# A change to a kernel

A Trainium2 kernel in raw Bass. Each change is traced through the code before it is run; then its result is given, and at the end why.

## The inputs

From the reference program:

~~~python
D_MODEL = 1024
BATCH = 1
SEQ = 512
DEPTH = 1
MLA_HEADS = 8
MLA_Q_LORA = 256
MLA_KV_LORA = 128
MLA_NOPE = 64
MLA_ROPE = 32
MLA_V = 64
MLA_QK = MLA_NOPE + MLA_ROPE
MLA_WIDTH = MLA_HEADS * MLA_V
ROPE_THETA = 10000.0
FOX_HEADS = 8
FOX_HEAD_DIM = 64
FOX_WIDTH = FOX_HEADS * FOX_HEAD_DIM
Q_BLOCK = 128
IN_SPLIT_SIZES = (MLA_Q_LORA, MLA_KV_LORA, MLA_ROPE, FOX_WIDTH, FOX_WIDTH, FOX_WIDTH, FOX_HEADS, D_MODEL, D_MODEL)
IN_COLS = MLA_Q_LORA + MLA_KV_LORA + MLA_ROPE + 3 * FOX_WIDTH + FOX_HEADS + 2 * D_MODEL
N_EXPERTS = 64
N_GROUPS = 8
TOPK_GROUPS = 4
TOP_K = 6
D_EXPERT = 256
D_SHARED = 256
ROUTED_SCALE = 2.5
EXPERT_BLOCK = 128
N_MOD = 6
NORM_EPS = 1e-6
NEG_INF = -1e30
HEAD_DIM = 64
H_NSA = 4
H_DIL = 6
H_SB = 6
DIL_PAIRS = ((128, 1), (512, 4), (2048, 16))
N_DIL_GROUPS = len(DIL_PAIRS)
H_PER_DIL = H_DIL // N_DIL_GROUPS
CMP_LEN = 32
CMP_STRIDE = 16
CMP_HIDDEN = 128
SEL_BLOCK = 64
SEL_TOPK = 16
WIN_NSA = 512
D_FF = 4 * D_MODEL
RMS_EPS = 1e-6
def setup_inputs(seed=0):
    out = dict(first_inputs(seed))
    for name, value in second_inputs(seed + 1).items():
        if name != "x":
            out[name + "_2"] = value
    return out
def setup_inputs(seed=0):
    import zlib
    import numpy as np
    out = dict(_drawn_inputs(seed))
    spreads = {}
    factors = {'g_mix_norm': 3.141,
     'g_q_lat': 8.0,
     'g_kv_lat': 6.682,
     'norm_mix_2': 4.624,
     'norm_mlp_2': 3.387,
     'qk_gain_nsa_2': 8.0,
     'qk_gain_dil_2': 8.0,
     'cmp_pe_2': 2.871}
    for name, (base, spread) in spreads.items():
        noise = np.random.default_rng([zlib.crc32(name.encode()), seed]).standard_normal(out[name].shape)
        drawn = base * np.exp(spread * noise) if base else spread * noise
        out[name] = jnp.asarray(drawn.astype(out[name].dtype))
    for name, factor in factors.items():
        out[name] = (out[name] * factor).astype(out[name].dtype)
    return out
~~~

## The kernel

This version passes the check below. Parts that the changes do not touch are left out, as marked.

~~~python
from contextlib import ExitStack, contextmanager
import concourse.bass as bass
from concourse import mybir
F32 = mybir.dt.float32
F32R = mybir.dt.float32r
BF16 = mybir.dt.bfloat16
I32 = mybir.dt.int32
U32 = mybir.dt.uint32
ACT = mybir.ActivationFunctionType
ALU = mybir.AluOpType
AX = mybir.AxisListType
P = 128
S = 512
NT = S // P
D = 1024
KD = D // P
EPS = 1e-6
NEG = -1e30
H1 = 8
Q_LORA, KV_LORA, ROPE, NOPE, DH = 256, 128, 32, 64, 64
# ... lines 21 to 23 left out
E = 64
NG = 8
TOPG = 4
TOPK = 6
# ... lines 28 to 30 left out
H_NSA, H_DIL, H_SB = 4, 6, 6
# ... lines 32 to 36 left out
        self.eng, self.sem, self.base, self.n = eng, sem, 0, 0
# ... lines 38 to 43 left out
        self.nc, self.ctx, self.stage_sems = nc, ctx, []
    def sem(self, name):
        self.stage_sems.append(self.nc.alloc_semaphore(name))
        return self.stage_sems[-1]
# ... lines 48 to 54 left out
    def sb(self, name, shape, dt=F32, ctx=None):
        return (ctx or self.ctx).enter_context(self.nc.sbuf_tensor(name, shape, dt))
    def dram(self, name, shape, dt=F32):
        return self.nc.dram_tensor(name, shape, dt).ap()
def bcast_rows(row, n):
    return row.broadcast_to([P, n])
def split_product(nc, out, left, right, start, stop):
    for i, (a, b) in enumerate(((0, 0), (0, 1), (1, 0))):
        mm = nc.tensor.matmul(out, left[a], right[b], start=start and i == 0, stop=stop and i == 2)
    return mm
def low_part(nc, dst, x, high):
    return nc.vector.tensor_tensor(dst, x, high.bitcast(F32), ALU.subtract)
def keep_busy(g, products, bank):
    for _ in range(products):
        g.nc.tensor.matmul(g.ps[:, bank, 0:P], g.ident[:], g.ident[:], start=True, stop=True)
class EarlyRaw:
    def __init__(self, g, name, ctx, kt=4):
# ... lines 72 to 80 left out
    def __init__(self, g, name, ctx, early, kt=4):
# ... lines 82 to 131 left out
def parts_of(cols, k, c0=0, c1=S):
    return [cols[:, a, k, c0:c1] for a in range(2)]
# ... lines 134 to 144 left out
        gain = g.sb("mix1_gain", [P, D], ctx=st)
        stat = g.sb("mix1_stat", [P, 3, NT], ctx=st)
        h = w[:, 0].rearrange("p k n -> p (k n)").rearrange("p (t d) -> p t d", t=NT)
        junk = g.mod[:, 2 * D:6 * D].rearrange("p (t d) -> p t d", t=NT)
# ... lines 149 to 154 left out
        s_gain = g.sem("mix1_gain_loaded")
# ... lines 156 to 159 left out
        s_sq = g.sem("mix1_squares_summed")
        s_ms = g.sem("mix1_mean_square_ready")
        s_h = g.sem("mix1_h_halves_ready")
        s_turn = g.sem("mix1_turned")
        s_hi = g.sem("mix1_high_ready")
# ... lines 165 to 194 left out
            def turn(half, t):
                pe.wait_ge(s_h, NT * half + t + 1)
                for k in range(4):
                    c = (4 * half + k) * P
                    tr = nc.tensor.transpose(turned_bank(half, t)[:, k * P:k * P + P], h[:, t, c:c + P], g.ident[:])
                tr.then_inc(s_turn, 1)
# ... lines 201 to 277 left out
        self.g, self.io, self.name = g, io, name
        self.slabs = range(first, first + count * self.WIDTH, self.WIDTH)
    def reserve(self, st, place=None):
# ... lines 281 to 289 left out
        link = Chain(pool, self.s_acc)
# ... lines 291 to 307 left out
def norm_stage(g, name, gain, hT, scale=None, shift=None, h_dram=None, out_x=None, fetch=None):
    nc = g.nc
    with g.stage() as st:
        h = g.x if out_x else g.sb(name + "_h", [P, NT, D], ctx=st)
        junk = g.sb(name + "_junk", [P, NT, D], ctx=st) if out_x else h
        gain_sb = g.sb(name + "_gain", [P, D], ctx=st)
        stat = g.sb(name + "_stat", [P, 3, NT], ctx=st)
        s_gain = g.sem(name + "_gain_loaded")
        s_sq = g.sem(name + "_squares_summed")
        s_ms = g.sem(name + "_mean_square_ready")
        s_h = g.sem(name + "_h_ready")
        s_t = g.sem(name + "_turned")
        s_hi = g.sem(name + "_high_ready")
# ... lines 321 to 347 left out
        def _(dve):
# ... lines 349 to 356 left out
            for t in range(NT):
                ins = nc.vector.scalar_tensor_tensor(h[:, t, :], g.x[:, t, :], stat[:, 1, t:t + 1], gain_sb[:],
                                                     ALU.mult, ALU.mult)
                if shift is not None:
                    link(ins)
                    ins = nc.vector.tensor_tensor(h[:, t, :], h[:, t, :], shift, ALU.add)
# ... lines 363 to 369 left out
        if not out_x:
            @block.tensor
            def _(pe):
                for t in range(NT):
                    pe.wait_ge(s_h, t + 1)
                    for half in range(2):
                        for k in range(4):
                            c = (4 * half + k) * P
                            tr = nc.tensor.transpose(g.ps[:, 2 * t + half, k * P:k * P + P], h[:, t, c:c + P], g.ident[:])
                        tr.then_inc(s_t, 1)
def front1_stage(g, io, hT, t1, early, fetch):
    nc = g.nc
    MLA_SCALE = 96 ** -0.5
    LAT = Q_LORA + KV_LORA
# ... lines 384 to 386 left out
    with g.stage() as st:
# ... lines 388 to 393 left out
        stat = g.sb("lat_stat", [P, 3, 2 * NT], ctx=st)
# ... lines 395 to 404 left out
        small = wide[:, 0:KD * 96].rearrange("p (k c) -> p k c", k=KD)
        junk = wide[:, NT * S:NT * S + NT * LAT].rearrange("p (t c) -> p t c", t=NT)
# ... lines 407 to 422 left out
        s_sq = g.sem("latent_squares")
        s_ms = g.sem("latent_mean_square")
# ... lines 425 to 509 left out
        def _(pool):
            pool.dma_start(small[:, :, 0:32], w_in[:, :, C_FL:C_FL + 32]).then_inc(s_small, 16)
            pool.dma_start(small[:, :, 32:64], w_in[:, :, C_KR:C_KR + 32]).then_inc(s_small, 16)
            pool.dma_start(small[:, :, 64:80], w_in[:, :, C_KR + 16:C_KR + 32]).then_inc(s_small, 16)
            pool.dma_start(small[:, :, 80:96], w_in[:, :, C_KR:C_KR + 16]).then_inc(s_small, 16)
# ... lines 515 to 517 left out
        def _(pe):
# ... lines 519 to 548 left out
            for k in range(3):
                pe.wait_ge(*done(1, k))
                for t in range(NT):
                    tr = nc.tensor.transpose(g.ps[:, 4 + k, t * P:t * P + P], lat[:, t, k * P:k * P + P], g.ident[:])
                tr.then_inc(s_t, 1)
# ... lines 554 to 576 left out
        def _(act):
            def high(q):
                w.high(act, 0, q, s_ps, 4, slabs[q // 2][2])
            def evacuate_slab(s):
                for t in range(2):
                    act.wait_ge(s_ps, 8 * s + 4 + t + 1)
                    evacuate(nc.scalar.copy, s, t).then_inc(s_act, 1)
# ... lines 584 to 590 left out
            for t in range(NT):
                nc.scalar.activation(junk[:, t, 0:Q_LORA], lat[:, t, 0:Q_LORA], ACT.Square, accum_out=stat[:, 0, t:t + 1])
                nc.scalar.activation(junk[:, t, Q_LORA:LAT], lat[:, t, Q_LORA:LAT], ACT.Square,
                                     accum_out=stat[:, 0, NT + t:NT + t + 1]).then_inc(s_sq, 1)
            act.wait_ge(s_ms, 1)
            nc.scalar.activation(stat[:, 2, :], stat[:, 1, :], ACT.Sqrt).then_inc(s_sq, 1)
# ... lines 597 to 616 left out
            for m in range(4):
                act.wait_ge(s_up, 8 + m + 1)
                nc.scalar.copy(qk[:, 1, m, :], g.ps[:, m, :]).then_inc(s_ua, 1)
        @block.vector
        def _(dve):
# ... lines 622 to 632 left out
            v.tensor_copy(smallp[:, 0], small).then_inc(s_smallp, 1)
            dve.wait_ge(s_smallp, 1)
            low_part(nc, smallp[:, 1], small, smallp[:, 0]).then_inc(s_smallp, 1)
# ... lines 636 to 639 left out
            dve.wait_ge(s_sq, NT)
            link(v.tensor_scalar(stat[:, 1, 0:NT], stat[:, 0, 0:NT], 1.0 / Q_LORA, EPS, ALU.mult, ALU.add))
            v.tensor_scalar(stat[:, 1, NT:2 * NT], stat[:, 0, NT:2 * NT], 1.0 / KV_LORA, EPS, ALU.mult, ALU.add).then_inc(s_ms, 1)
# ... lines 643 to 660 left out
            dve.wait_ge(s_sq, NT + 1)
# ... lines 662 to 697 left out
def mix1_stage(g, io, hT, t1, space, s_raw):
    nc = g.nc
    UNITS = 2 * H1 * NT
    LT, LV, U0 = 5, 7, 2
    GATES = 2 * D // P
# ... lines 703 to 719 left out
    with g.stage() as st:
        parts = g.sb("mix_parts", [P, 2, 2, 4, 2 * P], F32R, ctx=st)
        gate = g.sb("gate_cols", [P, GATES, S], ctx=st)
        oT = g.sb("o1T", [P, 2, 2 * 4, S], F32R, ctx=st)
        p = g.sb("mix_p", [P, 6, S], ctx=st)
        stats = g.sb("mix_stats", [P, 3, UNITS], ctx=st)
        beside = ModRest(g, io, "modw_second", 2 * D + MOD_EARLY * ModRest.WIDTH, 4 * D // ModRest.WIDTH - MOD_EARLY)
        beside.reserve(st, gate[:, GATES - 4:GATES, :].rearrange("p a s -> p (a s)").rearrange(
            "p (i k n) -> p i k n", i=2, k=KD))
        qk = g.mod[0:96, 0:4 * S].rearrange("p (a i s) -> p a i s", a=2, i=2)
        raw = space[:, 0].rearrange("p k n -> p (k n)").rearrange("p (i k n) -> p i k n", i=2, k=4)
        pt = space[:, 1].rearrange("p k n -> p (k n)").rearrange("p (i b s) -> p i b s", i=4, b=NT)
        s_hi = g.sem("m1_weights_high_ready")
        s_lo = g.sem("m1_weights_low_ready")
        s_gc = g.sem("m1_gate_chunk_done")
# ... lines 735 to 740 stand in the diff
        s_s = g.sem("m1_scores_ready")
        s_m = g.sem("m1_max_ready")
        s_e = g.sem("m1_exponentials_ready")
# ... lines 744 to 775 left out
        def _(sp):
            w_in = io["w_in"][0].rearrange("(k p) n -> p k n", p=P)
            def load(q):
                kind, i = SLABS[q]
                if q >= 2:
                    sp.wait_ge(s_hi, q - 1)
                    sp.wait_ge(s_lo, q - 1)
# ... lines 783 to 790 left out
            def fetch(h):
                if h >= 2:
                    sp.wait_ge(s_s, NT * (h - 1))
# ... lines 794 to 796 left out
                              (1, 0, NOPE, t1["kn_dram"][n * NOPE:(n + 1) * NOPE]), (1, NOPE, ROPE, t1["kpe_dram"])]
                else:
                    pieces = [(0, 0, DH, t1["fq_dram"][n * DH:(n + 1) * DH]), (0, DH, 2, t1["fqa_dram"][n]),
# ... lines 800 to 805 stand in the diff
                for q in range(2, len(SLABS)):
                    if q - 2 < len(ITEMS) // 2 and k == slab_split(q - 2) + 1:
                        load(q)
                if k > U0 and (k - U0) % NT == 0 and (k - U0) // NT + 1 < 2 * H1:
                    fetch((k - U0) // NT + 1)
            for q in range(len(ITEMS) // 2 + 2, len(SLABS)):
                load(q)
        @block.gpsimd
        def _(pool):
            beside.run(pool)
        @block.tensor
        def _(pe):
            def slab_ready(q):
                pe.wait_ge(s_hi, q + 1)
                pe.wait_ge(s_lo, q + 1)
            def column_tile(q, a, out, right, first, last):
                for j in range(4):
                    mm = split_product(nc, out, [parts[:, q % 2, s, j, a * P:a * P + P] for s in range(2)], right(j),
                                       first and j == 0, last and j == 3)
                return mm
            def dense(n):
# ... lines 827 to 834 left out
                else:
# ... lines 836 to 839 left out
                    column_tile(n // 2, i % 2, g.ps[:, 5, :], lambda j: parts_of(oT, j), True, True).then_inc(s_ma, 1)
            def mod_sum(i):
# ... lines 842 to 847 left out
                nc.tensor.matmul(g.ps[:, 5, :], g.ones[:], g.mod[:, c:c + 512], start=True, stop=True).then_inc(s_mp, 1)
            def soft_scores(u):
                h, t = head(u)
                n = (t + 1) * P
                rows = 96 if h < H1 else DH + 2
# ... lines 853 to 857 left out
                nc.tensor.matmul(g.ps[:, u % 2, t * P:n], g.identb[:], g.mask[:, 0, 384:512], start=False, stop=True).then_inc(s_s, 1)
            def soft_turn(u):
# ... lines 860 to 862 left out
                for b in range(u % NT + 1):
                    tr = nc.tensor.transpose(g.ps[:, 2, b * P:b * P + P], p[:, u % 6, b * P:b * P + P], g.ident[:])
                tr.then_inc(s_t, 1)
# ... lines 866 to 876 left out
            def fox_products():
                for j in range(KD):
# ... lines 879 to 886 left out
                    column_tile(q, j % 2, g.ps[:, 6 + j % 2, :], lambda i: parts_of(oT, 4 + i), True, True).then_inc(s_fx, 1)
            def out_products():
                for k in range(KD):
# ... lines 890 to 893 left out
                    for b in range(8):
                        t, n = b % NT, b // NT
                        if k == 0 and b == 0:
                            pe.wait_ge(s_e, UNITS)
                            pe.wait_ge(s_c, UNITS)
# ... lines 899 to 921 left out
        def _(act):
            def high(q):
# ... lines 924 to 927 left out
                nc.scalar.copy(parts[:, q % 2, 0], raw[:, q % 2]).then_inc(s_hi, 1)
            def gate_tanh(i):
                act.wait_ge(s_gc, gates_ready(i))
                nc.scalar.activation(gate[:, i, :], g.ps[:, 6 + i % 2, :], ACT.Tanh, scale=0.5).then_inc(s_ge, 1)
            def soft_exp(u):
# ... lines 933 to 936 left out
                nc.scalar.activation(p[:, u % 6, 0:n], scores(u), ACT.Exp, bias=stats[:, 0, u:u + 1],
                                     accum_out=stats[:, 1, u:u + 1]).then_inc(s_e, 1)
            def soft_copy(u):
# ... lines 940 to 943 left out
                nc.scalar.copy(pt[:, u % 4, 0:n, :], g.ps[:, 2, 0:n * P].rearrange("p (b s) -> p b s", s=P)).then_inc(s_c, 1)
            def mod_copy(i):
                c = 2 * D + 512 * i
                act.wait_ge(s_mp, i + 1)
                nc.scalar.copy(g.mod[:, c:c + 512], g.ps[:, 5, :]).then_inc(s_md, 1)
            def store_pair(n):
                act.wait_ge(s_o, 2 * NT * (n + 1))
                nc.scalar.copy(oT[:, 0, n, :], g.ps[:, 3 + n % 2, :]).then_inc(s_oh, 1)
            def merged_high(j):
                act.wait_ge(s_mr, j + 1)
                nc.scalar.copy(hT[:, 0, j, :], gate[:, j, :]).then_inc(s_mh, 1)
            high(0)
            high(1)
            for k in range(SLOTS):
# ... lines 958 to 961 left out
                for i in range(GATES):
                    if k == ITEM_SLOT[item_of("gate", gates_ready(i) - 1)]:
# ... lines 964 to 969 left out
                if k - U0 - LV >= 0 and (k - U0 - LV) % (2 * NT) == 2 * NT - 1 and k - U0 - LV < UNITS:
                    store_pair((k - U0 - LV) // (2 * NT))
            late = [q for q in range(2, len(SLABS)) if slab_split(q) >= SLOTS]
            for j in range(KD):
                if j % 2 == 1 and late and SLABS[late[0] - 2][0] == "fox":
                    high(late.pop(0))
# ... lines 976 to 981 stand in the diff
            def low(q):
                dve.wait_ge(s_hi, q + 1)
                low_part(nc, parts[:, q % 2, 1], raw[:, q % 2], parts[:, q % 2, 0]).then_inc(s_lo, 1)
            def soft_max(u):
                dve.wait_ge(s_s, u + 1)
                v.tensor_reduce(stats[:, 0, u:u + 1], scores(u), AX.X, ALU.max, negate=True).then_inc(s_m, 1)
            def scale(u):
                rows = p[:, u % 6, 0:(u % NT + 1) * P]
                dve.wait_ge(s_e, u + 1)
                v.reciprocal(stats[:, 2, u:u + 1], stats[:, 1, u:u + 1]).then_inc(s_ri, 1)
                dve.wait_ge(s_ri, u + 1)
                v.tensor_scalar(rows, rows, stats[:, 2, u:u + 1], None, ALU.mult).then_inc(s_f, 1)
            def gate_mla(j):
                dve.wait_ge(s_ma, j + 1)
                dve.wait_ge(s_ge, j + 1)
                v.scalar_tensor_tensor(gate[:, j, :], gate[:, j, :], 1.0, g.ps[:, 5, :], ALU.add, ALU.mult).then_inc(s_mg, 1)
            def store_low(n):
                dve.wait_ge(s_oh, n + 1)
                low_part(nc, oT[:, 1, n, :], g.ps[:, 3 + n % 2, :], oT[:, 0, n, :]).then_inc(s_ol, 1)
            def merge(j):
                dve.wait_ge(s_fx, j + 1)
                dve.wait_ge(s_ge, GATES)
                v.scalar_tensor_tensor(gate[:, KD + j, :], gate[:, KD + j, :], 1.0, g.ps[:, 6 + j % 2, :], ALU.add,
# ... lines 1005 to 1007 left out
                v.tensor_tensor(gate[:, j, :], gate[:, j, :], gate[:, KD + j, :], ALU.add).then_inc(s_mr, 1)
            def merged_low(j):
                dve.wait_ge(s_mh, j + 1)
                low_part(nc, hT[:, 1, j, :], gate[:, j, :], hT[:, 0, j, :]).then_inc(s_ml, 1)
            def add_out(b):
                t, n = b % NT, b // NT
                x, part = g.x[:, t, n * 512:n * 512 + 512], gate[:, b, :]
                dve.wait_ge(s_op, KD - 1 + b + 1)
# ... lines 1016 to 1022 stand in the diff
                if 0 <= k - U0 - 1 < UNITS:
                    scale(k - U0 - 1)
                for q in range(2, len(SLABS)):
                    if k == slab_split(q) + 1:
                        low(q)
                if 0 <= k - U0 < UNITS:
# ... lines 1029 to 1032 left out
                if k - U0 - LV >= 0 and (k - U0 - LV) % (2 * NT) == 2 * NT - 1 and k - U0 - LV < UNITS:
# ... lines 1034 to 1055 left out
def block1_mixer(g, io, dbg):
    nc = g.nc
    with ExitStack() as a:
# ... lines 1059 to 1064 left out
        s_mix = [nc.alloc_semaphore(f"m1_weights_loaded{i}") for i in range(2)]
        t1["v_fox"] = g.sb("v_fox", [P, NT, HW], ctx=a)
        t1["v_mla"] = g.sb("v_mla", [P, NT, HW], ctx=a)
        hT = g.sb("h1T", [P, 2, KD, S], F32R, ctx=a)
# ... lines 1069 to 1078 left out
def ffn_front_stage(g, io, hT, swp, r):
    nc = g.nc
    NB = BLOCKS + 4
    PAD = 8 * S
    DOWN_BANK = [0, 2, 4, 6, 1, 3, 5, 7]
    HID_BANK = [1, 3, 5, 7]
    LIST_BANK = 6
# ... lines 1086 to 1097 stand in the diff
        gi = g.sb("group_index", [P, NT, 8], U32, ctx=st)
        gf = g.sb("group_index_f", [P, NT, 8], ctx=st)
        same = g.sb("group_same", [P, NT, NG, TOPG], ctx=st)
        keep = g.sb("group_keep", [P, NT, NG], ctx=st)
        ei = g.sb("expert_index", [P, NT, 8], U32, ctx=st)
        ef = g.sb("expert_index_f", [P, NT * TOPK], ctx=st)
        oh = g.sb("onehot", [P, NT * TOPK, E], ctx=st)
        A = g.sb("assigned", [P, NT + 1, E], ctx=st)
        cnt = g.sb("counts", [P, 5, E], ctx=st)
        row = g.sb("expert_row", [P, NT, E], ctx=st)
# ... lines 1108 to 1111 left out
        be = g.sb("block_expert", [P, E + 2], ctx=st)
        lists = g.sb("row_lists", [P, NB], I32, ctx=st)
        lists_f = g.sb("row_lists_f", [P, NB], ctx=st)
        h = raw[:, 0, 0:2, :].rearrange("p a n -> p (a n)").rearrange("p (t d) -> p t d", t=NT)
        w = raw[:, 0, 2, 0:KD * E].rearrange("p (k n) -> p k n", k=KD)
        tmp = raw[:, 0, 2, KD * E:KD * E + NT * TOPK * E].rearrange("p (a e) -> p a e", e=E)
        sw = raw[:, 1]
# ... lines 1119 to 1131 stand in the diff
        s_turn = g.sem("ffn_turned")
        s_hi = g.sem("ffn_high_ready")
        s_lo = g.sem("ffn_low_ready")
        s_hst = g.sem("ffn_h_stored")
# ... lines 1136 to 1138 left out
        s_sp = g.sem("shared_product_ready")
        s_sg = g.sem("shared_sigmoid")
        s_hid = g.sem("shared_hidden_ready")
        s_hh = g.sem("shared_hidden_high_ready")
        s_hl = g.sem("shared_hidden_low_ready")
        s_dn = g.sem("shared_down_ready")
        s_wr = g.sem("wrouter_loaded")
        s_wp = g.sem("wrouter_parts_ready")
        s_ld = g.sem("route_loads")
        s_rt = g.sem("router_product_ready")
        s_sc = g.sem("scores_ready")
# ... lines 1150 to 1157 left out
        s_tl = g.sem("tile_listed")
        s_list = g.sem("row_lists_ready")
        s_be = g.sem("block_experts_ready")
        s_bes = g.sem("block_experts_stored")
# ... lines 1162 to 1168 stand in the diff
                sp.dma_start(sw[:, i, :].rearrange("p (k n) -> p k n", k=(KD, KD, 2)[i]),
                             io[key][0].rearrange("(k p) n -> p k n", p=P)).then_inc(s_sw[i], 16)
            for t in range(NT):
                sp.wait_ge(s_h, t + 1)
# ... lines 1173 to 1179 left out
            sp.wait_ge(s_wp, 2)
# ... lines 1181 to 1197 left out
        def _(pe):
            def turn(t):
                pe.wait_ge(s_h, t + 1)
                for half in range(2):
                    for k in range(4):
# ... lines 1203 to 1215 stand in the diff
                for k in range(KD):
                    c = k * F + (m % 2) * P
                    mm = split_product(nc, g.ps[:, HID_BANK[m], :], [swp[:, m // 2, a, c:c + P] for a in range(2)],
                                       parts_of(hT, k), k == 0, k == KD - 1)
                mm.then_inc(s_sp, 1)
            def list_rows(t):
                pe.wait_ge(s_hot, t + 1)
                pe.wait_ge(s_code, t + 1)
                for k in range(TOPK):
                    mm = nc.tensor.matmul(g.ps[:, LIST_BANK, 0:2 * NB], rows_hot[:, t % 2, k, :],
                                          coded[:, t % 2, k].rearrange("p c b -> p (c b)"),
# ... lines 1227 to 1245 stand in the diff
            for ahead in range(1, NT + 1):
                mm = nc.tensor.matmul(g.ps[:, 0, ahead * E:(NT + 1) * E], sums[:, 1, :],
                                      Ar[:, 0:NT + 1 - ahead, :].rearrange("p t e -> p (t e)"), start=False, stop=ahead == NT)
# ... lines 1249 to 1251 left out
            keep_busy(g, 8, 4)
            for t in range(NT):
                list_rows(t)
            keep_busy(g, 10, 4)
# ... lines 1256 to 1258 left out
            pe.wait_ge(s_hh, 2)
            pe.wait_ge(s_hl, 2)
            for c in range(8):
# ... lines 1262 to 1264 left out
                for k in range(2):
                    col = k * D + n * 512
                    mm = split_product(nc, g.ps[:, DOWN_BANK[c], :], parts_of(hidp, k, t * P, t * P + P),
# ... lines 1268 to 1270 left out
        def _(act):
            def shared_high(i):
                act.wait_ge(s_sw[i], 16)
# ... lines 1274 to 1281 stand in the diff
            for b in range(2 * NT):
                act.wait_ge(s_turn, b + 1)
# ... lines 1284 to 1292 stand in the diff
            for m in range(2):
                act.wait_ge(s_sp, m + 1)
                nc.scalar.activation(hid[:, m, :], g.ps[:, HID_BANK[m], :], ACT.Sigmoid).then_inc(s_sg, 1)
            shared_high(2)
            for t in range(NT):
                act.wait_ge(s_hot, t + 1)
                if t >= 2:
                    act.wait_ge(s_tl, t - 1)
                nc.scalar.mul(coded[:, t % 2, :, 0, :], blocks[:, t % 2], g.iota[:, P:P + 1])
                for k in range(TOPK):
                    ins = nc.scalar.mul(coded[:, t % 2, k, 1, :], blocks[:, t % 2, k, :], float(P * t + S * k - PAD))
# ... lines 1304 to 1310 stand in the diff
                n = c % 2 * 512
                nc.scalar.copy(shared[:, c // 2, n:n + 512], g.ps[:, DOWN_BANK[c], :])
        @block.vector
        def _(dve):
            v = nc.vector
            link = Chain(dve, s_dve)
            def shared_low(i):
                dve.wait_ge(s_swh, i + 1)
                low_part(nc, swp[:, i % 2, 1, :], sw[:, i, :], swp[:, i % 2, 0, :]).then_inc(s_swl, 1)
            def rows(t):
                link(v.scalar_tensor_tensor(h[:, t, :], g.x[:, t, :], stat[:, 1, t:t + 1], gain, ALU.mult, ALU.mult))
                v.tensor_tensor(h[:, t, :], h[:, t, :], shift, ALU.add).then_inc(s_h, 1)
            def rows_low(t):
                for b in (2 * t, 2 * t + 1):
                    dve.wait_ge(s_hi, b + 1)
# ... lines 1326 to 1346 stand in the diff
            rows_low(2)
# ... lines 1348 to 1359 stand in the diff
                link(v.max_index(gi[:, t, :], m8[:, t, 0, :], gs[:, t, :]))
            link(v.tensor_copy(gf[:], gi[:]))
            for t in range(NT):
                ins = v.tensor_tensor(same[:, t], g.iota[:, 0:NG].unsqueeze(2).broadcast_to([P, NG, TOPG]),
                                      gf[:, t, 0:TOPG].unsqueeze(1).broadcast_to([P, NG, TOPG]), ALU.is_equal)
            link(ins)
            link(v.tensor_reduce(keep[:], same[:], AX.X, ALU.add))
            groups = ch[:].rearrange("p t (a b) -> p (t a) b", a=NG)
            kept = keep[:].rearrange("p t a -> p (t a)").unsqueeze(2).broadcast_to([P, NT * NG, E // NG])
# ... lines 1369 to 1371 left out
            for t in range(NT):
                link(v.max(m8[:, t, 0, :], ch[:, t, :]))
                link(v.max_index(ei[:, t, :], m8[:, t, 0, :], ch[:, t, :]))
# ... lines 1375 to 1377 left out
            for t in range(NT):
                ins = v.tensor_reduce(A[:, t, :], oh[:, t * TOPK:t * TOPK + TOPK].rearrange("p k e -> p e k"), AX.X, ALU.add)
# ... lines 1380 to 1392 left out
            v.tensor_copy(r["be_col"][:], be[:, E:E + 1]).then_inc(s_be, 1)
# ... lines 1394 to 1397 left out
            for t in range(NT):
                ins = v.tensor_tensor(tmp[:, t * TOPK:t * TOPK + TOPK], oh[:, t * TOPK:t * TOPK + TOPK],
# ... lines 1400 to 1408 left out
            for t in range(NT):
                if t >= 2:
                    dve.wait_ge(s_tl, t - 1)
                own = slice(t * TOPK, t * TOPK + TOPK)
                v.tensor_tensor(blocks[:, t % 2], g.iota[:, 0:NB].unsqueeze(1).broadcast_to([P, TOPK, NB]),
                                place[:, 1, own].unsqueeze(2).broadcast_to([P, TOPK, NB]), ALU.is_equal)
                v.tensor_tensor(rows_hot[:, t % 2], g.iota[:, 0:P].unsqueeze(1).broadcast_to([P, TOPK, P]),
                                place[:, 0, own].unsqueeze(2).broadcast_to([P, TOPK, P]), ALU.is_equal).then_inc(s_hot, 1)
                if t == 1:
                    shared_low(2)
            for m in range(2):
                dve.wait_ge(s_sg, m + 1)
# ... lines 1421 to 1426 stand in the diff
            v.tensor_copy(r["row_asg_cols"][:], lists[:])
# ... lines 1428 to 1436 stand in the diff
                    i = (t % 2) * TOPK
                    ins = v.tensor_tensor(gate_tmp[:, i:i + TOPK], oh[:, t * TOPK:t * TOPK + TOPK],
                                          sc[:, t, :].unsqueeze(1).broadcast_to([P, TOPK, E]), ALU.mult)
                link(ins)
                link(v.tensor_reduce(r["gate"][:, 2 * half:2 * half + 2, :].rearrange("p t k -> p (t k)"), gate_tmp, AX.X, ALU.add))
            link(v.tensor_reduce(gsum[:, 0, :], r["gate"][:], AX.X, ALU.add))
            link(v.reciprocal(gsum[:, 1, :], gsum[:, 0, :]))
            v.scalar_tensor_tensor(r["gate"][:], r["gate"][:], ROUTED_SCALE, gsum[:, 1, :].unsqueeze(2).broadcast_to([P, NT, TOPK]),
                                   ALU.mult, ALU.mult)
def fetch_gate_up(sp, io, r, b):
    e = sp.value_load(r["be_row"][0:1, b:b + 1], min_val=0, max_val=E - 1)
# ... lines 1448 to 1457 left out
def load_expert_rows(sp, r, yk, t, j, sem):
    rows = r["y"].rearrange("(k t p) d -> p t k d", t=NT, p=P)
    sp.dma_start(yk[:, 2 * j:2 * j + 2, :], rows[:, t, 2 * j:2 * j + 2, :]).then_inc(sem, 16)
def rows_place(r, t):
    return r["raw"][:, t].rearrange("p a n -> p (a n)").rearrange("p (k d) -> p k d", k=TOPK)
def expert_stage(g, io, r, halves):
# ... lines 1464 to 1467 left out
    with g.stage() as st:
# ... lines 1469 to 1475 left out
        hT = g.sb("exp_hT", [P, 2, 2, 2, P], F32R, ctx=st)
        y = g.sb("exp_y", [P, 2, D], ctx=st)
        s_hi = [g.sem(f"{n}_high_ready") for n in ("first_half", "second_half", "down")]
        s_lo = [g.sem(f"{n}_low_ready") for n in ("first_half", "second_half", "down")]
# ... lines 1480 to 1490 left out
        s_hh = g.sem("hidden_turned_high_ready")
        s_hl = g.sem("hidden_turned_low_ready")
# ... lines 1493 to 1497 left out
        A, B, C = 0, 1, 2
# ... lines 1499 to 1531 left out
        def _(sp):
            used = used_blocks(sp)
            def gate_up(b, u, wait):
                e = sp.value_load(r["be_row"][0:1, bass.ds(b, 1)], min_val=0, max_val=E - 1)
                for half in range(2):
                    if wait:
                        sp.wait_ge(s_hi[half], b - 1)
                        sp.wait_ge(s_lo[half], b - 1)
# ... lines 1540 to 1543 left out
            def down(b, u, wait):
                e = sp.value_load(r["be_row"][0:1, bass.ds(b, 1)], min_val=0, max_val=E - 1)
                if wait:
                    sp.wait_ge(s_hi[C], b - 1)
                    sp.wait_ge(s_lo[C], b - 1)
# ... lines 1549 to 1560 left out
            for half in range(2):
                sp.wait_ge(s_hi[half], used + 1)
                sp.wait_ge(s_lo[half], used + 1)
            sp.wait_ge(s_hi[C], used)
            sp.wait_ge(s_lo[C], used)
# ... lines 1566 to 1609 left out
        def _(pe):
            def turn_rows(b, u, i, start):
# ... lines 1612 to 1615 left out
                for k in range(KD):
                    tr = nc.tensor.transpose(g.ps[:, k // 4, (k % 4) * P:(k % 4) * P + P],
                                             xg[:, u % 2, k::KD], g.ident[:])
                tr.then_inc(s_xt, 1)
            def gate_up(b, u, half):
                pe.wait_ge(s_hi[half], b + 1)
                pe.wait_ge(s_lo[half], b + 1)
# ... lines 1623 to 1626 left out
            def down(b, u, first, i=0):
                pe.wait_ge(s_hi[C], b)
                pe.wait_ge(s_lo[C], b)
                pe.wait_ge(s_hh, b)
                pe.wait_ge(s_hl, b)
# ... lines 1632 to 1638 left out
            def step(b, u, first, i):
# ... lines 1640 to 1651 left out
                for k in range(2):
                    tr = nc.tensor.transpose(g.ps[:, 4, k * P:k * P + P], h[:, k::2], g.ident[:])
                tr.then_inc(s_ht, 1)
# ... lines 1655 to 1738 left out
def combine_stage(g, io, r, gate_f, hT, fetch):
# ... lines 1740 to 1744 left out
    with g.stage() as st:
# ... lines 1746 to 1748 left out
        gain = g.sb("final_gain", [P, D], ctx=st)
        gain2 = g.sb("mix2_gain", [P, D], ctx=st)
        stat = g.sb("final_stat", [P, 2, 3, NT], ctx=st)
        acc = g.mod[:, 0:4 * D].rearrange("p (t d) -> p t d", t=NT)
        s_gain = [g.sem(f"final_gain_loaded{i}") for i in range(2)]
# ... lines 1754 to 1758 left out
        s_sq = [g.sem("final_squares_summed"), g.sem("mix2_squares_summed")]
        s_ms = [g.sem("final_mean_square_ready"), g.sem("mix2_mean_square_ready")]
        s_rt = [g.sem("final_root_ready"), g.sem("mix2_root_ready")]
# ... lines 1762 to 1764 left out
        s_hi = g.sem("mix2_high_ready")
        s_lo = g.sem("mix2_low_ready")
# ... lines 1767 to 1786 left out
        def _(pe):
# ... lines 1788 to 1798 left out
            def turn(t):
                pe.wait_ge(s_h, t + 1)
                if t >= 2:
                    pe.wait_ge(s_hi, 2 * t - 2)
                    pe.wait_ge(s_lo, 2 * t - 2)
                for half in range(2):
                    for k in range(4):
                        c = (4 * half + k) * P
                        tr = nc.tensor.transpose(turned(t, half)[:, k * P:k * P + P], h[:, t, c:c + P], g.ident[:])
                    tr.then_inc(s_turn, 1)
# ... lines 1809 to 1815 left out
        def _(act):
# ... lines 1817 to 1827 left out
            for t in range(NT):
                for k in range(OWN[t], TOPK):
                    ins = nc.scalar.mul(diag[:, t, k - 2, :], g.ident[:], r["gate"][:, t, k:k + 1])
# ... lines 1831 to 1849 left out
                    v.scalar_tensor_tensor(acc[:, t, :], yk[t % 3][:, k, :], r["gate"][:, t, k:k + 1], acc[:, t, :],
                                           ALU.mult, ALU.add).then_inc(s_used, 1)
# ... lines 1852 to 1896 left out
             "gate": g.sb("gate6", [P, NT, TOPK], ctx=a)}
        low_half = g.sb("split_low_half", [P, 2, 2, 2 * D], F32R, ctx=a)
        r["xg"] = g.sb("xg", [P, 2, D], ctx=a)
        hT = low_half.rearrange("p a b n -> p (a b n)").rearrange("p (a k s) -> p a k s", a=2, k=KD)
# ... lines 1901 to 1925 left out
def front2_stage(g, io, hT, raw, s_raw):
    nc = g.nc
    N = N_CMP
    DIL = 12 * 2
    UNITS = DIL + 8 * H_NSA
# ... lines 1931 to 2014 left out
    with g.stage() as st:
# ... lines 2016 to 2023 left out
        sq = g.sb("squares", [P, S], ctx=st)
# ... lines 2025 to 2029 left out
        small = g.sb("soft_small", [P, 8, 16], ctx=st)
# ... lines 2031 to 2037 left out
        hid = g.sb("cmp_gelu", [P, 2, 2, N], ctx=st)
        kc = g.sb("kc_rows", [N, 3, DH], ctx=st)
        vc = g.sb("vc_rows", [N, DH], ctx=st)
        gain = g.sb("kc_gain", [N, DH], ctx=st)
# ... lines 2042 to 2052 left out
        s_hi = g.sem("f2_weights_high_ready")
        s_lo = g.sem("f2_weights_low_ready")
# ... lines 2055 to 2057 left out
        s_sq = g.sem("f2_head_squared")
# ... lines 2059 to 2062 left out
        s_ms = g.sem("f2_kc_mean_square")
        s_rt = g.sem("f2_kc_root")
# ... lines 2065 to 2071 left out
        s_s = g.sem("f2_scores_ready")
# ... lines 2073 to 2096 left out
        s_tl = g.sem("f2_early_cols_low_ready")
# ... lines 2098 to 2565 left out
        def _(dve):
# ... lines 2567 to 2605 left out
            def scale_group(m):
# ... lines 2607 to 2610 left out
                for u in range(3 * m, 3 * m + 3):
                    rows = p[:, u % 6, 0:unit(u)[2] * P]
                    v.tensor_scalar(rows, rows, small[:, m, u % 3:u % 3 + 1], small[:, m, 10:11], ALU.mult,
                                    ALU.mult).then_inc(s_f, 1)
            def scale_gated(u):
                t, _, n, _, _ = unit(u)
                col = 3 * ((u - DIL) // 8) + 1 + u % 2
                rows = p[:, u % 6, 0:n * P]
# ... lines 2619 to 2660 left out
            def compressed(k):
                if k == CMP0 + 2:
                    dve.wait_ge(s_kv, 32)
                    dve.wait_ge(s_w1, 16 * 7)
                    for c in range(2):
                        src = kv[:, c, 1:S + 1].rearrange("p (n b) -> p b n", b=16)
                        for a in range(2):
                            ins = v.tensor_tensor(un[:, c, 8 * a:8 * a + 8, :], src[:, 0:16:2, a:a + N],
# ... lines 2669 to 2698 left out
                if k == c_s:
                    dve.wait_ge(s_xw, bank_read(k))
                    for h in range(H_NSA):
                        ins = v.tensor_tensor(cp[:, 4 * h:4 * h + 4, :],
# ... lines 2703 to 2708 left out
                if k == c_t[0] - 2:
                    dve.wait_ge(s_cx, 1)
                    dve.wait_ge(s_xe, bank_read(FOLLOW_SLOT[TILES.index(("gates", 0))]))
                    for h in range(H_NSA):
                        ins = v.tensor_tensor(cp[:, 4 * h:4 * h + 4, :], cp[:, 4 * h:4 * h + 4, :], mk[:, 0, :, 0:N], ALU.mult)
# ... lines 2714 to 2720 left out
                    v.tensor_tensor(cp[:], cp[:], cm[:, 2, :].unsqueeze(2).broadcast_to([P, 16, N]), ALU.mult).then_inc(s_cp, 1)
# ... lines 2722 to 2768 left out
def mlp_up_stage(g, io, hT, u, early, fetch):
# ... lines 2770 to 2772 left out
    with g.stage() as st:
# ... lines 2774 to 2776 left out
        s_sq = g.sem("square_ready")
# ... lines 2778 to 2825 left out
        def _(dve):
            def squares(i, base, grp):
                for m in range(4):
                    c = 4 * grp + m
                    dve.wait_ge(s_re, 2 * base + c + 1)
                    nc.vector.tensor_tensor(strip(i, c), strip(i, c), strip(i, c), ALU.mult).then_inc(s_sq, 1)
# ... lines 2832 to 2839 left out
def mlp_down_stage(g, io, u, out, early):
# ... lines 2841 to 2843 left out
    with g.stage() as st:
# ... lines 2845 to 2888 left out
        def _(act):
            def body(i, base, place):
                for c in range(2):
                    at_least(act, s_ps, 4 * base, 8 * c - 8)
                    nc.scalar.copy(up[:, c, 0], u[:, bass.ds(8 * i + 4 * c, 4), :]).then_inc(s_uh, 1)
# ... lines 2894 to 2897 left out
        def _(dve):
            def body(i, base, place):
                for c in range(2):
                    at_least(dve, s_ps, 4 * base, 8 * c - 8)
                    dve.wait_ge(s_uh, 2 * i + c + 1)
                    low_part(nc, up[:, c, 1], u[:, bass.ds(8 * i + 4 * c, 4), :], up[:, c, 0]).then_inc(s_ul, 1)
# ... lines 2904 to 2925 left out
def build(nc, io, out, dbg={}, upto=9):
    with ExitStack() as ctx:
        g = Ctx(nc, ctx)
        g.ps = ctx.enter_context(nc.psum_tensor("ps", [P, 8, 512], F32))
        g.x = g.sb("x", [P, NT, D])
        g.ident = g.sb("ident", [P, P])
        g.identb = g.sb("identb", [P, P], BF16)
        g.tri = g.sb("tri", [P, P])
        g.ones = g.sb("ones", [P, P])
        g.mask = g.sb("mask", [P, 5, 512], BF16)
# ... lines 2936 to 2941 stand in the diff
            moe_and_mixer2(g, io)
        mlp2(g, io, out)
_INS = ["x", "c", "positions", "w_mod", "b_mod", "g_mix_norm", "w_in", "b_forget", "g_q_lat", "w_q_up", "g_kv_lat",
        "w_kv_up", "w_o_mla", "w_o_fox", "w_out", "g_ffn_norm", "w_router", "b_router", "w_exp_gate", "w_exp_up",
# ... lines 2946 to 2974 left out
    arrays, io = {}, {}
# ... lines 2976 to 2978 left out
        io[name] = nc.dram_tensor(f"in_{name}", a.shape, mybir.dt.from_np(a.dtype), kind="ExternalInput").ap()
# ... lines 2980 to 2983 left out
~~~

## The check

Each version is built for the chip and then run in the instruction-level simulator with its race detector on. The run must end, and the outputs must be finite and agree with the reference within bounds. A version can fail by a data race, a semaphore race, a deadlock, NaN or inf, wrong values, a read of memory that it has not written, or a refusal by the build. The simulator fills memory that was never written with NaN and refuses most reads of bytes that still belong to an earlier tile.

## Change 1, to the kernel above

~~~diff
--- before.py
+++ after.py
@@ -735,6 +735,7 @@
         s_ge = g.sem("m1_gate_ready")
         s_ma = g.sem("m1_mla_product_ready")
         s_mg = g.sem("m1_mla_product_gated")
+        s_xa = g.sem("m1_out_added")
         s_mp = g.sem("m1_mod_summed")
         s_md = g.sem("m1_mod_copied")
         s_qk = [g.sem(f"m1_head_loaded{i}") for i in range(2)]
@@ -800,6 +801,7 @@
                               (1, 0, DH, t1["fk_dram"][n * DH:(n + 1) * DH]), (1, DH, 2, t1["fka_dram"][n])]
                 for a, at, rows, src in pieces:
                     sp.dma_start(qk[at:at + rows, a, h % 2, :], src).then_inc(s_qk[h % 2], 16)
+            sp.dma_start(g.mod[:, 0:D], bcast_rows(io["g_ffn_norm"], D)).then_inc(g.s_ffn_gain, 16)
             fetch(0)
             fetch(1)
             for k in range(SLOTS):
@@ -976,6 +978,10 @@
                 merged_high(j)
             for q in late:
                 high(q)
+            for t in range(NT):
+                act.wait_ge(s_xa, NT + t + 1)
+                junk = gate[:, KD + 2 * t:KD + 2 * t + 2, :].rearrange("p a s -> p (a s)")
+                nc.scalar.activation(junk, g.x[:, t, :], ACT.Square, accum_out=g.squares[:, t:t + 1])
         @block.vector
         def _(dve):
             v = nc.vector
@@ -1016,7 +1022,7 @@
                 v.scalar_tensor_tensor(part, g.ps[:, b, :], 0.5, g.mod[:, 2 * D + n * 512:2 * D + n * 512 + 512], ALU.mult,
                                        ALU.mult).then_inc(s_og, 1)
                 dve.wait_ge(s_og, b + 1)
-                v.tensor_tensor(x, part, x, ALU.add)
+                v.tensor_tensor(x, part, x, ALU.add).then_inc(s_xa, 1)
             low(0)
             low(1)
             for k in range(SLOTS):
@@ -1086,12 +1092,13 @@
     raw, xg = r["raw"], r["xg"]
     with g.stage() as st:
         stat = g.sb("ffn_stat", [P, 3, NT], ctx=st)
-        small = g.sb("router_rows_hidden", [P, 2 * D], F32R, ctx=st)
+        small = g.sb("router_and_one_hot_rows", [P, 2 * D], F32R, ctx=st)
         coded = g.sb("coded_blocks", [P, 2, TOPK, 2, NB], F32R, ctx=st)
         sums = g.sb("tri_ones", [P, 2, P], F32R, ctx=st)
         Ar = g.sb("assigned_parts", [P, NT + 1, E], F32R, ctx=st)
         br = g.sb("brouter", [P, E], ctx=st)
         sc = g.sb("scores", [P, NT, E], ctx=st)
+        cols = g.sb("score_cols", [E, S], ctx=st)
         ch = g.sb("choice", [P, NT, E], ctx=st)
         m8 = g.sb("top8", [P, NT, NG, 8], ctx=st)
         gs = g.sb("group_score", [P, NT, NG], ctx=st)
@@ -1119,13 +1126,14 @@
         blocks = xg.rearrange("p u d -> p (u d)")[:, 0:2 * TOPK * NB].rearrange("p (i k b) -> p i k b", i=2, k=TOPK)
         wp = small[:, 0:2 * KD * E].rearrange("p (a k n) -> p a k n", a=2, k=KD)
         rows_hot = small[:, 0:2 * TOPK * P].rearrange("p (i k q) -> p i k q", i=2, k=TOPK)
-        hidp = small.rearrange("p (a m s) -> p a m s", a=2, m=2)
+        hidp = hT[:, :, 0:2, :]
         gain = g.mod[:, 0:D]
         shared = g.mod[:, 0:4 * D].rearrange("p (t d) -> p t d", t=NT)
         shift, scale = (g.mod[:, i * D:(i + 1) * D] for i in (3, 4))
         hid = scale.rearrange("p (i s) -> p i s", i=2)
         gate_tmp = scale[:, 0:2 * TOPK * E].rearrange("p (a e) -> p a e", e=E)
-        s_gain = g.sem("ffn_gain_loaded")
+        s_cols = g.sem("score_columns_ready")
+        s_rows = g.sem("score_rows_turned")
         s_sq = g.sem("ffn_squares_summed")
         s_ms = g.sem("ffn_mean_square_ready")
         s_h = g.sem("ffn_h_ready")
@@ -1162,7 +1170,6 @@
         block = st.enter_context(nc.Block())
         @block.sync
         def _(sp):
-            sp.dma_start(gain, bcast_rows(io["g_ffn_norm"], D)).then_inc(s_gain, 16)
             sp.dma_start(w, io["w_router"][0].rearrange("(k p) n -> p k n", p=P)).then_inc(s_wr, 16)
             sp.dma_start(br[:], bcast_rows(io["b_router"], E)).then_inc(s_ld, 16)
             for i, key in enumerate(("w_sh_gate", "w_sh_up", "w_sh_down")):
@@ -1203,13 +1210,18 @@
                         c = (4 * half + k) * P
                         tr = nc.tensor.transpose(g.ps[:, 2 * t + half, k * P:k * P + P], h[:, t, c:c + P], g.ident[:])
                     tr.then_inc(s_turn, 1)
-            def router(t):
-                pe.wait_ge(s_hi, 2 * t + 2)
-                pe.wait_ge(s_lo, 2 * t + 2)
+            def router():
+                pe.wait_ge(s_wp, 2)
+                pe.wait_ge(s_hi, 2 * NT)
+                pe.wait_ge(s_lo, 2 * NT)
                 for k in range(KD):
-                    mm = split_product(nc, g.ps[:, 2 * t, 0:E], parts_of(hT, k, t * P, t * P + P), parts_of(wp, k, 0, E),
-                                       k == 0, k == KD - 1)
+                    mm = split_product(nc, g.ps[0:E, 0, :], parts_of(wp, k, 0, E), parts_of(hT, k), k == 0, k == KD - 1)
                 mm.then_inc(s_rt, 1)
+            def turn_scores():
+                pe.wait_ge(s_cols, 1)
+                for t in range(NT):
+                    tr = nc.tensor.transpose(g.ps[:, 2, t * E:t * E + E], cols[:, t * P:t * P + P], g.ident[0:E, 0:E])
+                tr.then_inc(s_rows, 1)
             def shared_product(m):
                 pe.wait_ge(s_swh, m // 2 + 1)
                 pe.wait_ge(s_swl, m // 2 + 1)
@@ -1227,19 +1239,19 @@
                                           start=t == 0 and k == 0, stop=t == NT - 1 and k == TOPK - 1)
                 mm.then_inc(s_tl, 1)
             keep_busy(g, 32, 7)
-            turn(0)
-            turn(1)
-            pe.wait_ge(s_wp, 2)
-            router(0)
-            turn(2)
-            router(1)
-            turn(3)
-            router(2)
-            router(3)
+            for t in range(NT):
+                turn(t)
+                if t + 1 < NT:
+                    keep_busy(g, 12, 7)
+            pe.wait_ge(s_hi, 1)
+            pe.wait_ge(s_lo, 1)
+            keep_busy(g, 12, 0)
+            router()
+            keep_busy(g, 6, 4)
+            turn_scores()
             shared_product(0)
             shared_product(1)
             keep_busy(g, 12, 5)
-            pe.wait_ge(s_sc, NT)
             pe.wait_ge(s_sums, 2)
             pe.wait_ge(s_A, 1)
             nc.tensor.matmul(g.ps[:, 0, 0:(NT + 1) * E], sums[:, 0, :], Ar[:].rearrange("p t e -> p (t e)"), start=True, stop=False)
@@ -1274,8 +1286,6 @@
                 if i == 2:
                     act.wait_ge(s_sp, 2)
                 nc.scalar.copy(swp[:, i % 2, 0, :], sw[:, i, :]).then_inc(s_swh, 1)
-            for t in range(NT):
-                nc.scalar.activation(h[:, t, :], g.x[:, t, :], ACT.Square, accum_out=stat[:, 0, t:t + 1]).then_inc(s_sq, 1)
             act.wait_ge(s_ms, 1)
             nc.scalar.activation(stat[:, 2, :], stat[:, 1, :], ACT.Sqrt).then_inc(s_sq, 1)
             shared_high(0)
@@ -1284,9 +1294,10 @@
                 k, t = 4 * (b % 2), b // 2
                 nc.scalar.copy(hT[:, 0, k:k + 4, t * P:t * P + P],
                                g.ps[:, b, :].rearrange("p (k q) -> p k q", k=4)).then_inc(s_hi, 1)
-            for t in range(NT):
-                act.wait_ge(s_rt, t + 1)
-                nc.scalar.activation(sc[:, t, :], g.ps[:, 2 * t, 0:E], ACT.Sigmoid).then_inc(s_sc, 1)
+            act.wait_ge(s_rt, 1)
+            nc.scalar.activation(cols[:], g.ps[0:E, 0, :], ACT.Sigmoid).then_inc(s_cols, 1)
+            act.wait_ge(s_rows, 1)
+            nc.scalar.copy(sc[:].rearrange("p t e -> p (t e)"), g.ps[:, 2, 0:NT * E]).then_inc(s_sc, 1)
             nc.scalar.copy(sums[:, 0, :], g.tri[:]).then_inc(s_sums, 1)
             nc.scalar.copy(sums[:, 1, :], g.ones[:]).then_inc(s_sums, 1)
             shared_high(1)
@@ -1304,7 +1315,7 @@
                 ins.then_inc(s_code, 1)
             for m in range(2):
                 act.wait_ge(s_hid, m + 1)
-                act.wait_ge(s_tl, NT)
+                act.wait_ge(s_sp, 4)
                 nc.scalar.copy(hidp[:, 0, m, :], hid[:, m, :]).then_inc(s_hh, 1)
             for c in range(8):
                 act.wait_ge(s_dn, c + 1)
@@ -1326,21 +1337,20 @@
                     k = 4 * (b % 2)
                     low_part(nc, hT[:, 1, k:k + 4, t * P:t * P + P], g.ps[:, b, :].rearrange("p (k q) -> p k q", k=4),
                              hT[:, 0, k:k + 4, t * P:t * P + P]).then_inc(s_lo, 1)
+            v.tensor_scalar(stat[:, 1, :], g.squares[:], 1.0 / D, EPS, ALU.mult, ALU.add).then_inc(s_ms, 1)
+            dve.wait_ge(g.s_ffn_gain, 16)
+            link(v.scalar_tensor_tensor(gain, scale, 1.0, gain, ALU.add, ALU.mult))
+            dve.wait_ge(s_sq, 1)
+            link(v.reciprocal(stat[:, 1, :], stat[:, 2, :]))
+            rows(0)
+            rows(1)
             v.memset(A[:, NT, :], 0.0)
             v.memset(cnt[:, 4, :], 1.0)
-            dve.wait_ge(s_gain, 16)
-            link(v.scalar_tensor_tensor(gain, scale, 1.0, gain, ALU.add, ALU.mult))
+            rows_low(0)
             dve.wait_ge(s_wr, 16)
             v.tensor_copy(wp[:, 0], w).then_inc(s_wp, 1)
             dve.wait_ge(s_wp, 1)
             low_part(nc, wp[:, 1], w, wp[:, 0]).then_inc(s_wp, 1)
-            dve.wait_ge(s_sq, NT)
-            v.tensor_scalar(stat[:, 1, :], stat[:, 0, :], 1.0 / D, EPS, ALU.mult, ALU.add).then_inc(s_ms, 1)
-            dve.wait_ge(s_sq, NT + 1)
-            link(v.reciprocal(stat[:, 1, :], stat[:, 2, :]))
-            rows(0)
-            rows(1)
-            rows_low(0)
             rows(2)
             rows_low(1)
             rows(3)
@@ -1348,12 +1358,12 @@
             rows_low(3)
             shared_low(0)
             dve.wait_ge(s_ld, 16)
+            dve.wait_ge(s_sc, 1)
+            link(v.tensor_tensor(ch[:], sc[:], br[:].unsqueeze(1).broadcast_to([P, NT, E]), ALU.add))
             for t in range(NT):
-                dve.wait_ge(s_sc, t + 1)
-                link(v.tensor_tensor(ch[:, t, :], sc[:, t, :], br[:], ALU.add))
                 for n in range(NG):
                     ins = v.max(m8[:, t, n, :], ch[:, t, n * 8:n * 8 + 8])
-                link(ins)
+            link(ins)
             link(v.tensor_tensor(gs[:], m8[:, :, :, 0], m8[:, :, :, 1], ALU.add))
             for t in range(NT):
                 link(v.max(m8[:, t, 0, :], gs[:, t, :]))
@@ -1421,6 +1431,9 @@
                 link(v.tensor_tensor(hid[:, m, :], g.ps[:, HID_BANK[m], :], hid[:, m, :], ALU.mult))
                 dve.wait_ge(s_sp, m + 3)
                 v.tensor_tensor(hid[:, m, :], g.ps[:, HID_BANK[2 + m], :], hid[:, m, :], ALU.mult).then_inc(s_hid, 1)
+            for m in range(2):
+                dve.wait_ge(s_hh, m + 1)
+                low_part(nc, hidp[:, 1, m, :], hid[:, m, :], hidp[:, 0, m, :]).then_inc(s_hl, 1)
             dve.wait_ge(s_tl, NT)
             link(v.tensor_copy(lists_f[:], g.ps[:, LIST_BANK, 0:NB]))
             link(v.scalar_tensor_tensor(lists[:], lists_f[:], float(PAD), g.ps[:, LIST_BANK, NB:2 * NB], ALU.add, ALU.add))
@@ -1428,9 +1441,6 @@
             link(v.tensor_scalar(r["row_tok"][:], lists[:], S - 1, None, ALU.bitwise_and))
             link(v.tensor_scalar(lists[:], lists[:], float(TOPK * S), 4096.0, ALU.is_ge, ALU.mult))
             v.tensor_tensor(r["row_tok"][:], r["row_tok"][:], lists[:], ALU.add).then_inc(s_list, 1)
-            for m in range(2):
-                dve.wait_ge(s_hh, m + 1)
-                low_part(nc, hidp[:, 1, m, :], hid[:, m, :], hidp[:, 0, m, :]).then_inc(s_hl, 1)
             dve.wait_ge(s_hl, 2)
             for half in range(2):
                 for t in (2 * half, 2 * half + 1):
@@ -2936,6 +2946,8 @@
         g.iota = g.sb("iota", [P, P + 8])
         g.ropec = g.sb("ropec", [P, 2])
         g.cond = g.sb("silu_c", [P, KD])
+        g.squares = g.sb("x_squares", [P, NT])
+        g.s_ffn_gain = nc.alloc_semaphore("ffn_gain_loaded")
         with ExitStack() as b1:
             g.mod = g.sb("mod", [P, 6 * D], ctx=b1)
             block1_mixer(g, io, dbg)
~~~

### Trace

1. Hunks in order.
- mix1: new semaphore `s_xa`.
- mix1 SP: new DMA of `g_ffn_norm` into `g.mod[:, 0:D]` on `g.s_ffn_gain`, issued before `fetch(0)`.
- mix1 ACT tail: Squares of `g.x[:, t, :]` into `gate[:, 8+2t:10+2t]`, sums into `g.squares`.
- `add_out` increments `s_xa`.
- ffn: `small` renamed; new `cols` [64, 512]; `hidp` moves onto `hT[:, :, 0:2, :]`; `s_gain` goes, `s_cols` and `s_rows` come.
- ffn SP: gain load removed.
- `router()` writes `g.ps[0:E, 0, :]`; `turn_scores` writes bank 2.
- PE order changes, with `keep_busy` on banks 7, 0, 4; `pe.wait_ge(s_sc, NT)` removed.
- ACT: Squares removed; one sigmoid, one copy; the `hidp` wait becomes `s_sp >= 4`.
- DVE: prologue reordered; one `ch` add; `hidp` low part moved earlier.
- build: `g.squares`, `g.s_ffn_gain`.

2. Who else uses `g.mod[:, 0:D]` in mix1? `qk = g.mod[0:96, 0:4 * S].rearrange("p (a i s) -> p a i s", a=2, i=2)`. With S = 512 the element offset is a·1024 + i·512 + s. So `qk[:, 0, 0, :]` is columns 0 to 511, `qk[:, 0, 1, :]` is 512 to 1023, and a = 1 is 1024 to 2047. D is 1024. The new DMA writes columns 0 to 1023 on all 128 partitions, which on partitions 0 to 95 is exactly both slots of a = 0.

3. Is the new DMA ordered against `fetch`? `fetch(h)` runs `sp.dma_start(qk[at:at + rows, a, h % 2, :], src).then_inc(s_qk[h % 2], 16)`. Its only printed wait is `if h >= 2: sp.wait_ge(s_s, NT * (h - 1))`.
- h = 0: no wait. Its a = 0 pieces go to slot 0, columns 0 to 511.
- h = 1: no wait; slot 1, columns 512 to 1023.
- h = 8, a FoX head: the printed pieces `(0, 0, DH, ...)` and `(0, DH, 2, ...)` write partitions 0 to 65, columns 0 to 511. The wait is `s_s >= 28`.
- h = 15: slot 1, after `s_s >= 56`.

The a = 0 pieces of the MLA heads stand in lines 794 to 796, which are left out; the FoX pieces are printed and overlap regardless. `g.s_ffn_gain` is new, so the diff holds all of its uses: one increment in mix1 and one wait, `dve.wait_ge(g.s_ffn_gain, 16)`, in the ffn stage. No instruction in mix1 waits on it. The Trainium skill, page "DMA: Bandwidth & Descriptors", states that DMAs sharing an engine or queue are not ordered, and that only a wait on the first DMA's completion semaphore orders a dependent one. The gain DMA and the fetches write the same SBUF bytes with no such wait: a write-write race. `soft_scores` then reads `qk` on PE under `s_qk`.

4. What would `gain` hold if the race went unreported? The fetches for h = 8 to 15 come late and write query data over partitions 0 to 65, columns 0 to 1023. The ffn stage keeps `gain = g.mod[:, 0:D]` and no longer loads it. `scalar_tensor_tensor(gain, scale, 1.0, gain, ...)` would multiply by query values on those partitions, so `h` would be wrong there: wrong values, later than the race.

5. The moved Squares. `add_out(b)` has `t = b % NT`, `n = b // NT`. Tile t is complete after b = 4 + t, when `s_xa` = 5 + t, given calls in b order (the calling loop is left out). `act.wait_ge(s_xa, NT + t + 1)` asks 5, 6, 7, 8, which matches. The junk slots are `gate[:, 8:10]` to `gate[:, 14:16]`, 1024 elements each, matching `g.x[:, t, :]`. `add_out` uses `gate[:, b]` with b ≤ 7, disjoint from them. `merge(j)` reads `gate[:, KD + j]` and increments `s_mr`; ACT's `merged_high(7)` waits `s_mr >= 8` before the Squares. `g.squares` is read in the next stage; the stage exit, lines 48 to 54, is left out.

6. `s_sq` count in ffn. The four Square increments are gone; only Sqrt increments, to 1, and `dve.wait_ge(s_sq, 1)` agrees. `stat[:, 1, :]` is written, `s_ms` goes to 1, Sqrt reads it, and the reciprocal rewrites it only after `s_sq >= 1`.

7. `keep_busy` banks. `keep_busy(g, 12, 7)` follows turns 0, 1, 2, which write banks 0 to 5. Bank 7 is first turned in `turn(3)`; the Trainium skill, page "PSUM — Partial Sum Buffer", says matmuls complete in program order. Readers of bank 7 wait `s_turn >= 8` (ACT) and `s_hi >= 8` (DVE). `keep_busy(g, 12, 0)` follows `s_hi >= 1` and `s_lo >= 1`, the two readers of bank 0. `keep_busy(g, 6, 4)` follows the router's waits for 8 and 8, so bank 4 is free.

8. `router()`. Stationary `wp[:, a, k, 0:64]` is [128, 64], moving `hT[:, a, k, 0:512]` is [128, 512], output [64, 512] fp32, one bank. The sigmoid reads it after `s_rt >= 1`. `turn_scores` transposes [64, 128] blocks with `g.ident[0:E, 0:E]` into [128, 64] at columns 0, 64, 128, 192 of bank 2, after `s_cols >= 1`. Each transpose overwrites its own columns. ACT copies 256 columns after `s_rows >= 1`. Shapes and engines are legal.

9. The removed `pe.wait_ge(s_sc, NT)` guarded the count matmul into bank 0. PE has already waited `s_cols >= 1`, the completion of bank 0's last reader. Bank 2 is rewritten as `DOWN_BANK[1]` after `s_hh >= 2`; `s_A` also descends from `dve.wait_ge(s_sc, 1)`. Both banks stay guarded.

10. `hidp` on `hT`. PE readers of `hT` are the router and shared products 0 to 3; `act.wait_ge(s_sp, 4)` covers all by matmul order. The low part waits on `s_hh`. Could moving it before `dve.wait_ge(s_tl, NT)` form a cycle? `s_hh` needs `s_hid`, which DVE gives just before, and `s_sp >= 4`, which DVE has already waited for at m = 1. No cycle among printed lines; the place of shared products 2 and 3 is left out.

11. The single `link(ins)` after 32 `max` instructions: they write disjoint `m8` slices and read `ch` after a linked add. Whether DVE waits for the last one's completion depends on `Chain`, which is left out. Space grows by 2 KiB for `cols` and 16 bytes for `g.squares`.

12. Weighing. The overlap of the gain DMA with `qk` is certain from printed lines and is met at the start of mix1, when `fetch(0)` is issued directly after it with no wait. The corrupted `gain` of step 4 is also certain but shows only in the outputs. The open point of step 11 lies later still. The forecast is a data race on `g.mod[0:96, 0:1024]`, with wrong values second.

Verdict before the run: it fails with a data race (chance of passing: 2 in 100).

### Result

The version failed with a data race.

~~~text
RaceCondition: Single-core race (core 0)
WRITE(mod) without proper synchronization with prior op WRITE(mod) that updates ffn_gain_loaded to 16, but this WRITE only waited on ffn_gain_loaded >= 0. Both are SDMA packets (numbered per (queue, engine) ring, over the whole run, in the order their producers registered them): prior is packets on HWDGE queue of SP (qSPDynamicHW) engines 0,1,2,3,4,5,6,7,8,9,10,11,12,13,14,15 (#60 on engine 0); current is packets on HWDGE queue of SP (qSPDynamicHW) engines 0,1,2,3,4,5,6,7,8,9,10,11,12,13,14,15 (#61 on engine 0): the two DMAs spray these bytes over their engines differently (or the simulator do [cut]
Prior Instruction I-1312 :  SP DMACopy out=[dt.float32@mod_set:[[6144, 128], [1, 1024]]] in=[dt.float32@in_g_ffn_norm_set:[[0, 128], [1, 1024]]] queue=qSPDynamicHW mode=Copy oob_is_err=True cce_op=AluOpType.bypass single_packet=False ant_dge_precooked=True  update:S[ffn_gain_loaded]+=16
Current Instruction I-1313 :  SP DMACopy out=[dt.float32@mod_set:[[6144, 64], [1, 512]]] in=[dt.float32@qn_T_set:[[512, 64], [1, 512]]] queue=qSPDynamicHW mode=Copy oob_is_err=True cce_op=AluOpType.bypass single_packet=False ant_dge_precooked=False  update:S[m1_head_loaded0]+=16
~~~

## Trying a fix

Steps 2 and 3 found it: prior I-1312 is the gain DMA, current I-1313 the first 64-row `fetch(0)` piece. A repair needs all `qk` reads over: `s_s >= UNITS`. The early `s_hl` likewise frees `LIST_BANK` too soon, unless a left-out line guards it; `s_list` restores that.

~~~diff
--- before.py
+++ after.py
@@ -802,5 +802,4 @@
                 for a, at, rows, src in pieces:
                     sp.dma_start(qk[at:at + rows, a, h % 2, :], src).then_inc(s_qk[h % 2], 16)
-            sp.dma_start(g.mod[:, 0:D], bcast_rows(io["g_ffn_norm"], D)).then_inc(g.s_ffn_gain, 16)
             fetch(0)
             fetch(1)
@@ -813,4 +812,6 @@
             for q in range(len(ITEMS) // 2 + 2, len(SLABS)):
                 load(q)
+            sp.wait_ge(s_s, UNITS)
+            sp.dma_start(g.mod[:, 0:D], bcast_rows(io["g_ffn_norm"], D)).then_inc(g.s_ffn_gain, 16)
         @block.gpsimd
         def _(pool):
@@ -1272,4 +1273,6 @@
             pe.wait_ge(s_hl, 2)
             for c in range(8):
+                if DOWN_BANK[c] == LIST_BANK:
+                    pe.wait_ge(s_list, 1)
                 t, n = c // 2, c % 2
                 if DOWN_BANK[c] == LIST_BANK:
~~~

PE raises `s_s` to 64 only after its last read of `qk`, so the gain DMA then follows every fetch and read. It stands last on SP and holds up no load. `s_list` needs only `s_tl >= NT`, which PE has already given, so no cycle arises. The gain may still be in flight at the stage's end; the left-out exit must allow that. Space is unchanged. A pass is likely. Chance of passing: 86 in 100.

The patched version passed the check.

The run confirms that the late gain DMA cures the race; the patched version was not run on a chip. The early load of the gain stays but gives up its overlap with most of mix1. The `s_list` wait rests on a guess at left-out lines, no run tested it alone, and it may be order beyond need: the context of the patch shows that the kernel already has a branch `if DOWN_BANK[c] == LIST_BANK:` there, whose body is left out and may hold such a wait. `s_list` does not need "only `s_tl >= NT`": DVE first passes `dve.wait_ge(s_hh, m + 1)`, which still closes no cycle.

## Why change 1 failed

The rule comes from the Trainium skill, page "DMA: Bandwidth & Descriptors": a shared queue does not order a DMA's write after an earlier DMA's write, and a wait on the first DMA's full completion count does. Before the change the gain was loaded in the ffn stage, so these fetches met no such write.

A chip would be harmed: head 0's query could be overwritten, and by the code the later FoX fetches write over the gain on partitions 0 to 65 (not run).

The trace in hindsight. Steps 2 and 3 decided it, and their write-write race holds. Step 3 rested on left-out lines for the MLA pieces; the message shows that `fetch(0)` writes columns 0 to 511. The fault of step 4, the overwritten `gain`, is absent from the patched version, where the load follows every fetch. That PE waits on `s_qk` before it reads `qk` stands in left-out lines and is supported by the pass.

Steps 5, 10 and 11 rested on left-out lines (stage exit and `add_out` order, the place of shared products 2 and 3, `Chain`); the patched version keeps those lines unchanged, which settles them for the simulator only. Step 10 did not ask what else the later `s_hl` had guarded: the reads of `LIST_BANK`, which is also `DOWN_BANK[3]`. Whether a left-out line guards them without the `s_list` wait, the run does not show.

To carry over. When a load is hoisted into an earlier stage, work out the byte range of its destination against every view that stage takes of the same tensor, as `qk` does of `g.mod`. Where DMAs on the SP queue write those bytes, as `fetch` does, issue it only when semaphore waits, or waits and a barrier, put it after the last write and the last engine read of those bytes, directly or through an engine that has itself waited, since a shared queue does not order one DMA's write after another's.
